# A change to a kernel

A Trainium2 kernel in raw Bass for eight cores. Each change is traced through the code before it is run; then its result is given, and at the end why.

## The inputs

From the reference program:

~~~python
D_MODEL = 1024
BATCH = 8
SEQ = 2048
DEPTH = 1
CHUNK = 64
HEAD_DIM = 64
D_FF = 2816
EPS = 1e-6
NEG_INF = -1e30
H_A = 8
KV_A = 2
G_A = H_A // KV_A
WINDOW_A = 128
BACK_A = WINDOW_A // CHUNK
H_B = 8
BACK_B = 8
REL_CLIP = 128
N_REL = 2 * REL_CLIP + 1
QA = H_A * HEAD_DIM
KVA = KV_A * HEAD_DIM
QB = H_B * HEAD_DIM
D_IN = QA + 2 * KVA + 3 * QB
SPLITS = (QA, QA + KVA, QA + 2 * KVA, QA + 2 * KVA + QB, QA + 2 * KVA + 2 * QB)
D_MIX = QA + QB
N_MOD = 9
kernel_name = "hybrid_chunk_causal_swa_sink_relbias_macaron"
def setup_inputs(seed: int = 0) -> dict:
    key = jax.random.key(seed)
    ks = jax.random.split(key, 32)
    f32 = jnp.float32
    def w(k, shape, fan_in, mult=1.0):
        return jax.random.normal(k, shape, f32) * (mult * fan_in ** -0.5)
    def gain(k, n):
        return 1.0 + 0.05 * jax.random.normal(k, (DEPTH, n), f32)
    def bias(k, n):
        return 0.02 * jax.random.normal(k, (DEPTH, n), f32)
    return {
        "x": jax.random.normal(ks[0], (BATCH, SEQ, D_MODEL), f32),
        "c": jax.random.normal(ks[1], (BATCH, D_MODEL), f32),
        "w_ada": w(ks[2], (DEPTH, D_MODEL, N_MOD * D_MODEL), D_MODEL, 0.3),
        "b_ada": bias(ks[3], N_MOD * D_MODEL),
        "g_pre_ffn1": gain(ks[4], D_MODEL),
        "w_gate1": w(ks[5], (DEPTH, D_MODEL, D_FF), D_MODEL),
        "w_up1": w(ks[6], (DEPTH, D_MODEL, D_FF), D_MODEL),
        "w_down1": w(ks[7], (DEPTH, D_FF, D_MODEL), D_FF),
        "g_post_ffn1": gain(ks[8], D_MODEL),
        "g_pre_mix": gain(ks[9], D_MODEL),
        "w_in": w(ks[10], (DEPTH, D_MODEL, D_IN), D_MODEL),
        "b_in": bias(ks[11], D_IN),
        "sinks_a": jax.random.normal(ks[12], (DEPTH, H_A), f32),
        "rel_bias_b": 0.5 * jax.random.normal(ks[13], (DEPTH, H_B, N_REL), f32),
        "g_grp_a": gain(ks[14], QA),
        "g_grp_b": gain(ks[15], QB),
        "w_out": w(ks[16], (DEPTH, D_MIX, D_MODEL), D_MIX),
        "b_out": bias(ks[17], D_MODEL),
        "g_post_mix": gain(ks[18], D_MODEL),
        "g_pre_ffn2": gain(ks[19], D_MODEL),
        "w_gate2": w(ks[20], (DEPTH, D_MODEL, D_FF), D_MODEL),
        "w_up2": w(ks[21], (DEPTH, D_MODEL, D_FF), D_MODEL),
        "w_down2": w(ks[22], (DEPTH, D_FF, D_MODEL), D_FF),
        "g_post_ffn2": gain(ks[23], D_MODEL),
    }
~~~

## The kernel

This version passes the check below. Parts that the changes do not touch are left out, as marked.

~~~python
import numpy as np
import concourse.bass as bass
import concourse.mybir as mybir
from contextlib import ExitStack
from concourse.bass_utils import run_bass_kernel_spmd
F32 = mybir.dt.float32
BF16 = mybir.dt.bfloat16
AF = mybir.ActivationFunctionType
ALU = mybir.AluOpType
D = 1024
SEQ = 2048
DFF = 2816
NJ = DFF // 128
TPH = 8
NFIRST = 7
EPS = 1e-6
class Tally:
    def __init__(self):
        self.now = {}
        self.value = {}
    def up(self, name, key, by):
        self.now[name] = self.now.get(name, 0) + by
        self.value[(name,) + key] = self.now[name]
class Dry:
    def then_inc(self, *a):
        return self
    def emit(self, *a, **k):
        return self
# ... lines 29 to 31 left out
    def __init__(self, engine, sems):
        self.engine = engine
        self.sems = sems
        self.seen = {}
    def wait_ge(self, name, value):
        if self.engine is not None and self.seen.get(name, 0) < value:
            self.seen[name] = value
            self.engine.wait_ge(self.sems[name], value)
def _win_perm():
    QA0, KA0, VA0, QB0, KB0, VB0 = 0, 512, 640, 768, 1280, 1792
    idx = []
    for g in range(4):
        for kv in range(2):
            h = kv * 4 + g
            idx += list(range(QA0 + h * 64, QA0 + (h + 1) * 64))
    idx += list(range(QB0, QB0 + 512)) + list(range(KB0, KB0 + 512)) + list(range(VB0, VB0 + 512))
    idx += list(range(KA0, KA0 + 128)) + list(range(VA0, VA0 + 128))
    return np.array(idx, dtype=np.int64)
HORDER = [0, 2, 4, 6, 1, 3, 5, 7]
# ... lines 51 to 66 left out
def build_nc(stage=3, dbg=False):
    nc = bass.Bass("TRN2", target_bir_lowering=False)
    def din(name, shape, dt=F32):
        return nc.dram_tensor(name, list(shape), dt, kind="ExternalInput")
# ... lines 71 to 90 left out
    out_d = nc.dram_tensor("out", [SEQ, D], F32, kind="ExternalOutput").ap()
    ggd = nc.dram_tensor("gg_rows", [3, 8, 128], F32, kind="Internal").ap()
    es = ExitStack()
    def sb(name, shape, dt):
        return es.enter_context(nc.sbuf_tensor(name, list(shape), dt))
    X = sb("X", [128, TPH, D], F32)
    HT = sb("HT", [128, 8, 1024], BF16)
    R1 = sb("R1", [128, 11264], F32)
    R2 = sb("R2", [128, 11264], F32)
    RING = sb("RING", [128, 3, 8, 512], BF16)
    KAP = sb("KAP", [128, 512], BF16)
    KBP = sb("KBP", [128, 4, 512], BF16)
    VAP = sb("VAP", [128, 4, 130], BF16)
    VBP = sb("VBP", [128, 4, 520], BF16)
    GG = sb("GG", [128, 1024], F32)
    EA = sb("EA", [128, 2, 8, 128], BF16)
    EB = sb("EB", [128, 2, 8, 128], BF16)
    FAR = sb("FAR", [128, 16], F32)
    XH = sb("XH", [128, 2, 1024], F32)
    SG = sb("SG", [128, 2, 512], F32)
    COLA = sb("COLA", [128, 80], F32)
    COLB = sb("COLB", [128, 69], F32)
    MODT = COLA[:, 0:72]
    ADOT = sb("ADOT", [128, 72], F32)
    GMOD = sb("GMOD", [128, 3, 8], F32)
    IDENT = sb("IDENT", [128, 128], F32)
    IDENTB = sb("IDENTB", [128, 128], BF16)
    YB = sb("YB", [128, 1024], BF16)
    GC = sb("GC", [128, 8], F32)
    SC = sb("SC", [128, 8], BF16)
    NHALF = sb("NHALF", [128, 2], F32)
    EXPS = sb("EXPS", [128, 16], F32)
    EPSC = sb("EPSC", [128, 1], F32)
    SINK = sb("SINK", [128, 8], F32)
    ST = sb("ST", [128, 128], F32)
    BHL = sb("BHL", [128, 1664], BF16)
    ONES = sb("ONES", [128, 128], BF16)
    PSALL = es.enter_context(nc.psum_tensor("psall", [128, 8, 512], F32))
    PS = [PSALL[:, i, :] for i in range(8)]
    PSB = PSALL[:].bitcast(BF16)
    GT = YB[0:8, 0:256].bitcast(F32)
    SCB = KBP[:, 0:2, :].rearrange("p a b -> p (a b)")
    SCW = KBP[:, 2:4, :].rearrange("p a (b m) -> p (a b) m", m=128)
    JNK = SG[:].bitcast(BF16)[:, 0, :]
    HTB = HT[:].rearrange("p k t -> p (k t)")
    HTF = HTB.bitcast(F32)
    VECA = HTF[0:80, 3072:3200]
    VECB = HTF[0:69, 3200:3328]
    BROW0 = HTF[0:1, 0:1664]
    BLO0 = HTB[0:1, 4096:4096 + 1664]
    XHB = XH[:].bitcast(BF16)
    R1b = R1[:].bitcast(BF16)
    R2b = R2[:].bitcast(BF16)
    RINGF = RING[:].bitcast(F32).rearrange("p s k c -> p s (k c)")
    SG1B = SG[:].bitcast(BF16)[:, 1, :]
    XBUF = [XHB[:, 0, 0:1024], XHB[:, 1, 0:1024], YB[:], SG1B]
    WOUT = R1b[:, 14336:22528].rearrange("p (i k c) -> p i k c", i=2, c=512)
    ADAB = [R1b[:, a:a + 4096].rearrange("p (k c) -> p k c", c=512) for a in (3072, 11264, 7168, 18432)]
    AT = R1b.rearrange("p (b j t) -> p b j t", b=2, t=512)
    WD = R2b.rearrange("p (j t) -> p j t", t=1024)
    QAT = R2b[:, 0:4096].rearrange("p (g t) -> p g t", t=1024)
    QBT = R2b[:, 4096:8192].rearrange("p (g t) -> p g t", t=1024)
    KBT = R2b[:, 8192:12288].rearrange("p (g t) -> p g t", t=1024)
    KAT = R2b[:, 12288:13312]
    VA = R2b[:, 13312:14352].rearrange("p (t e) -> p t e", e=130)
    VB = R2b[:, 14352:18512].rearrange("p (t e) -> p t e", e=520)
    PT = [R1b[:, 11264 + i * 1024:12288 + i * 1024] for i in range(3)]
    PT += [R2b[:, 18512 + i * 1024:19536 + i * 1024] for i in range(3)]
    NPT = 5
    C_PSQ, C_PR, C_FSQ, C_FR, C_ON, C_OR, C_DEN, C_SQRT = 0, 16, 24, 32, 40, 56, 72, 104
# ... lines 161 to 163 left out
    def done(name, *key):
        tallies[live[0]].up(name, key, 1)
        return sems.get(name), 1
    def landed(name, *key):
        tallies[live[0]].up(name, key, 16)
        return sems.get(name), 16
    def at(name, *key):
        return name, tallies[0].value[(name,) + key] if live[0] else 0
    def gu_order(n):
        o = [(g, jj, 0) for g in range(n) for jj in range(2)] + [(g, jj, 1) for g in range(n) for jj in range(2)]
        return o + [(g, jj, tb) for g in range(n, 11) for jj in range(2) for tb in range(2)]
# ... lines 175 to 177 left out
    ORDER = [[gu_order(7), rest], [gu_order(2), rest]]
    def made(hf, f, j, tb):
        g, jj = divmod(j, 2)
        if f == 1 and tb == 0 and g < NFIRST + 3:
            return "part_u", hf, g, jj
        if f == 1 and tb == 1 and g < NFIRST:
            g += 11
        return "mul", hf, f, ORDER[hf][f].index((g, jj, tb))
# ... lines 186 to 188 left out
    def add(item, slot=None):
        if slot is None:
            slot = cycle[0]
            cycle[0] = (slot + 1) % 3
        ring.append(item)
        slot_of[item] = slot
        before_in_slot[item] = holder.get(slot)
        holder[slot] = item
    for hf in range(2):
# ... lines 198 to 215 left out
    def rbuf(slot):
        if slot < 3:
            return RING[:, slot, :, :]
        if slot >= 8:
            return ADAB[slot - 6]
        return R2b[:, (slot - 3) * 4096:(slot - 2) * 4096].rearrange("p (k c) -> p k c", c=512)
    def in_ring(item):
        return "ring%d" % slot_of[item], item
    def by_dma(hf, s, t):
        return hf == 1 and s < 2 and t < TPH - 1
    def xbuf_of(s, t):
        return t % 2 if s else 2 + t % 2
    def turned(hf, s, t):
        return ("flip%d" % xbuf_of(s, t) if by_dma(hf, s, t) else "turned"), hf, s, t
    def evac(hf, i, g, tb):
        n = {0: 1, 1: 5, 2: 9, 4: 0}[i] + g + 13 * tb
        return ("evac_a" if n % 2 == 0 else "evac_d"), hf, i, g, tb
    TRIO = ((0, QAT, 48, "qa"), (1, QBT, 52, "qb"), (2, KBT, 56, "kb"))
    LATE_PARTS = 14
    def weighted(kind, ko):
        return kind == "A" or ko >= -1
    class Plan:
        def __init__(self, hf):
            self.pairs, self.first = [], []
            for m in range(TPH):
                M = hf * TPH + m
                self.first.append(len(self.pairs))
                self.pairs += [(m, "A", ko) for ko in (-1, 0) if M + ko >= 0]
                self.pairs += [(m, "B", ko) for ko in (-4, -3, -2, -1, 0) if M + ko >= 0]
            self.n = len(self.pairs)
            self.first.append(self.n)
            self.place, self.tenant, turn, holder = [], [], 0, {}
            for s, (m, kind, ko) in enumerate(self.pairs):
                i = NPT if ko == -4 else turn % NPT
                turn += ko != -4
                self.place.append(i)
                self.tenant.append(holder.get(i))
                holder[i] = s
            self.todo = {e: [] for e in ("pe", "act", "dve", "pool", "dma")}
            self.info = {}
            self.hf = hf
            self.describe(hf)
            self.order = {e: [] for e in self.todo}
            self.bank = {}
            self.run()
        def step(self, engine, name, length, after, rank=3, banks=0, frees=None):
            self.info[name] = (engine, length, [a for a in after if a is not None], rank, banks, frees)
            self.todo[engine].append(name)
        def describe(self, hf):
            step, first, n = self.step, self.first, self.n
            fills = [("proj", i, g, 1) for i in range(3) for g in range(4)] + [("proj", 4, 0, 1)]
            fills += [("va", 4, 5), ("va", 6, 7)] + [("vb", t) for t in range(4, TPH)]
            parts = [("part", g, jj, p) for g in range(NFIRST + 3) for jj in range(2) for p in range(2)]
            self.fills, self.parts = fills, parts
            item_of = {}
            for f in fills:
                item_of[f] = (("win", f[1], 0) if f[1] < 3 else ("win", 4, 1)) if f[0] == "proj" else ("win", 4 if f[0] == "va" else 3, 1)
            for f in parts:
                item_of[f] = ("gu", f[1])
            items = [("win", i, 0) for i in range(3)] + [("win", 4, 1), ("win", 3, 1)] + [("gu", g) for g in range(NFIRST + 3)]
# ... lines 276 to 298 left out
            for f in parts:
                mods = [(w, m) for w in ("mod_a", "mod_d") for m in range(4)]
                step("pe", f, 1.73, [("landed", item_of[f])] + mods, 3, 1)
                g, jj, p = f[1:]
                if p == 0:
                    step("act", ("tanh", g, jj), 0.61, [f, prev], 1)
                    step("dve", ("part_g", g, jj), 0.7, [("tanh", g, jj)], 1, 0, f)
                else:
                    step("dve", ("part_u", g, jj), 0.7, [f, ("part_g", g, jj)], 1, 0, f)
                    prev = ("part_u", g, jj)
            for s, (m, kind, ko) in enumerate(self.pairs):
                need = []
                if m >= 4:
                    need += [("evac", 0 if kind == "A" else 1, g, 1) for g in range(4)]
                if m + ko >= 4:
                    need += [("evac", 4, 0, 1)] if kind == "A" else [("evac", 2, g, 1) for g in range(4)]
                step("pe", ("score", s), 0.44, need, 2, 2)
                old = self.tenant[s]
                step("act", ("exp", s), 1.25 if ko == -4 else 1.06, [("score", s), None if old is None else ("pv", old)], 0, 0, ("score", s))
                need = [("exp", s)]
                if weighted(kind, ko):
                    step("dve", ("weigh", s), 0.71, [("exp", s)], 0)
                    need = [("weigh", s)]
                if m + ko >= 4:
                    need.append(("evac", "va", (m + ko) // 2 * 2, (m + ko) // 2 * 2 + 1) if kind == "A" else ("evac", "vb", m + ko))
                if s == first[m] and m:
                    need.append(("fin", m - 1))
                step("pe", ("pv", s), 0.29, need, 1)
            for m in range(TPH):
                step("dve", ("fin", m), 2.6, [("pv", first[m + 1] - 1), ("back", m - 2) if m >= 2 else None], 0)
                step("dve", ("onsq", m), 1.5, [("fin", m)], 1)
                step("pool", ("onroot", m), 1.1, [("onsq", m)], 0)
                step("dve", ("scale", m), 1.05, [("onroot", m), ("turn", m - 1) if m else None], 0)
                step("pe", ("turn", m), 0.46, [("scale", m)], 0, 1)
                step("dve", ("oht", m), 1.25, [("turn", m)], 0, 0, ("turn", m))
                for hh in range(2):
                    step("pe", ("out", m, hh), 1.95, [("oht", m)], 0, 1)
                    step("act", ("osq", m, hh), 0.82, [("out", m, hh)], 0)
                    step("dve", ("ogate", m, hh), 0.72, [("osq", m, hh)], 0, 0, ("out", m, hh))
                step("pool", ("oroot", m), 1.4, [("osq", m, 1)], 0)
                step("dve", ("oadd", m), 1.3, [("ogate", m, 1), ("oroot", m)], 0)
                step("act", ("fsq", m), 1.28, [("oadd", m)], 1)
                step("pool", ("froot", m), 1.1, [("fsq", m)], 0)
                step("dve", ("pre", m), 0.78, [("froot", m)], 0)
                step("pe", ("back", m), 0.46, [("pre", m)], 0, 2)
                step("act", ("mod_a", m), 1.85, [("back", m)], 0, 0, ("back", m, "a"))
                step("dve", ("mod_d", m), 1.38, [("back", m)], 0, 0, ("back", m, "d"))
        def run(self):
            info, n = self.info, self.n
            end = {}
            free_at = {e: 0.0 for e in self.todo}
            hop = {"pe": 0.15, "act": 0.12, "dve": 0.12, "pool": 0.12, "dma": 1.5}
            pool = {b: 0.0 for b in range(5)}
            opened = [False]
            done_fills = [0]
            parts_from = [None]
            now = 0.0
            left = sum(len(v) for v in self.todo.values())
            def ready(name):
                t = 0.0
                for a in info[name][2]:
                    if a not in end:
                        return None
                    t = max(t, end[a] + (hop[info[a][0]] if info[a][0] != info[name][0] else 0.0))
                return t
            def choose(kind, banks):
                idle = [b for b in sorted(pool) if pool[b] <= now + 1e-9]
                if kind == "score":
                    pairs = [[b, b + 1] for b in idle if b + 1 in idle]
                    return min(pairs, key=lambda v: (v[0] % 2, max(pool[v[0]], pool[v[1]])), default=None)
                if len(idle) < banks:
                    return None
                idle.sort(key=lambda b: ((b ^ 1) in idle and b < 4, pool[b]))
                return sorted(idle[:banks])
            def next_score():
                return min([v[1] for v in self.todo["pe"] if v[0] == "score"], default=n)
            def worth(engine, name, t):
                rank = info[name][3]
                if engine != "pe":
                    return (rank + t, t)
                s = next_score()
                if name in self.fills:
                    k = self.fills.index(name)
                    behind = k < 13 and k + 1 < 14.0 * (s + 1) / self.first[4]
                    return (1.5 if behind else 3, t)
                if name in self.parts:
                    k = self.parts.index(name)
                    if parts_from[0] is None:
                        parts_from[0] = s
                    share = (s - parts_from[0]) / max(1, n - parts_from[0])
                    behind = s < n and k < (len(self.parts) - LATE_PARTS) * share
                    if s < n and k >= len(self.parts) - LATE_PARTS + 2:
                        return None
                    return (1.5 if behind else 3, t)
                return (rank, t)
            while left:
                issued = False
                for engine in self.todo:
                    if free_at[engine] > now + 1e-9:
                        continue
                    best = None
                    seen = set()
                    for name in self.todo[engine]:
                        kind = "fill" if name in self.fills else name[0]
                        if engine in ("pe", "pool", "dma") and kind in seen and kind in ("score", "pv", "fill", "part", "load", "wd", "landed", "turn", "out", "back"):
                            continue
                        seen.add(kind)
# ... lines 406 to 449 left out
    PLAN = [Plan(0), Plan(1)]
    def kv_from(hf, m, ko):
        mk = m + ko
        if mk >= 0:
            return KAT[:, mk * 128:(mk + 1) * 128], [KBT[:, j, mk * 128:(mk + 1) * 128] for j in range(4)], VA[:, mk, :], VB[:, mk, :]
        pk = 4 + mk
        return KAP[:, pk * 128:(pk + 1) * 128], [KBP[:, j, pk * 128:(pk + 1) * 128] for j in range(4)], VAP[:, pk, :], VBP[:, pk, :]
    def head(kind, a, i):
        return 4 * a + i if kind == "A" else 8 + 2 * i + a
    def wd_free(hf, f, q):
        if f == 1:
            return [("pv", hf, PLAN[hf].n - 1)] + ([("kv%d" % i,) for i in range(4)] if hf == 0 else [])
        if hf == 1:
            return [("down", 0, 1, TPH - 1, 1)]
        return [("up", 0, 0, [i for i, o in enumerate(ORDER[0][0]) if o[0] == 3 + q // 2][-1])] if q < 10 else []
    def pe_program(e, w):
        drained = {}
        def claim(b):
            for ev in drained.pop(b, ()):
                w.wait_ge(*at(*ev))
        def ht_wait(hf, s, ts):
            for t in ts:
                if hf == 0 and s == 0:
                    t = max(t, 3)
                w.wait_ge(*at("mod_a", hf, s, t))
                w.wait_ge(*at("mod_d", hf, s, t))
        def back(hf, s, t, xb, b0, b1):
            w.wait_ge(*at("scaled", hf, s, t))
            claim(b0)
            claim(b1)
            ins = None
            for k in range(8):
                bk, c0 = (b1, (k - 4) * 128) if k >= 4 else (b0, k * 128)
                ins = e.transpose(out=PSB[:, bk, c0:c0 + 128], in_=XBUF[xb][:, k * 128:(k + 1) * 128], identity=IDENTB[:])
            ins.then_inc(*done("turned", hf, s, t))
            drained[b0] = [("mod_d", hf, s, t)]
            drained[b1] = [("mod_a", hf, s, t)]
        def gg_row(s, bank):
            w.wait_ge(*at("gcol", s))
            claim(bank)
            e.transpose(out=PS[bank][0:8, 0:128], in_=GC[:], identity=IDENT[:]).then_inc(*done("ggt", s))
            drained[bank] = [("gt", s)]
        def gu(hf, f, hooks):
            s = 2 * f
            for i, (g, jj, tb) in enumerate(ORDER[hf][f]):
# ... lines 495 to 507 left out
                for k in range(8):
                    ins = e.matmul(PS[bU][:], lhsT=rb[:, k, 256 + jj * 128:256 + (jj + 1) * 128],
                                   rhs=HT[:, k, tb * 512:(tb + 1) * 512], start=(k == 0), stop=(k == 7))
                ins.then_inc(*done("up", hf, f, i))
                drained[bG] = [("silu", hf, f, i)]
                drained[bU] = [("mul", hf, f, i)]
# ... lines 514 to 550 left out
        for t in range(4):
            w.wait_ge(*at("scaled", 0, 0, t))
            ins = None
            for k in range(8):
                ins = e.transpose(out=PSB[:, k // 2, (k % 2) * 512 + t * 128:(k % 2) * 512 + (t + 1) * 128],
                                  in_=XBUF[t][:, k * 128:(k + 1) * 128], identity=IDENTB[:])
            ins.then_inc(*done("turned", 0, 0, t))
        for b in range(4):
            drained[b] = [("mod_d" if b % 2 == 0 else "mod_a", 0, 0, 3)]
# ... lines 560 to 569 left out
        def first_hooks(i):
            if i == 11:
                back(0, 0, 4, 0, 6, 7)
            if i == 12:
                back(0, 0, 5, 1, 6, 7)
                back(0, 0, 6, 2, 6, 7)
            if i == 13:
                back(0, 0, 7, 0, 6, 7)
            if i == 21:
                gg_row(0, 7)
        def second_hooks(i):
            if i == 3:
                back(1, 0, 7, 0, 6, 7)
        def proj(hf, i, g, tb, bank):
            item = ("win", hf, i, tb if i >= 3 else 0)
            w.wait_ge(*at(*in_ring(item)))
            ht_wait(hf, 1, range(tb * 4, tb * 4 + 4))
            claim(bank)
            for k in range(8):
                ins = e.matmul(PS[bank][:], lhsT=rbuf(slot_of[item])[:, k, g * 128:(g + 1) * 128],
                               rhs=HT[:, k, tb * 512:(tb + 1) * 512], start=(k == 0), stop=(k == 7))
            ins.then_inc(*done("proj", hf, i, g, tb))
            drained[bank] = [evac(hf, i, g, tb)]
            spent[item] = ("proj", hf, i, g, tb)
        def proj_v(hf, t, bank):
# ... lines 595 to 600 left out
            for k in range(8):
                e.matmul(PS[bank][:], lhsT=HT[:, k, t * 128:(t + 1) * 128], rhs=rbuf(slot_of[item])[:, k, 0:512],
                         start=(k == 0), stop=False)
            e.matmul(PS[bank][:], lhsT=ONES[:, :], rhs=BHL[:, 0:512], start=False, stop=True).then_inc(*done("projv", hf, t))
            drained[bank] = [("vb", hf, t)]
            spent[item] = ("projv", hf, t)
        def proj_va(hf, t, bank, c0):
# ... lines 608 to 617 left out
            e.matmul(PS[bank][:, c0:c0 + 128], lhsT=ONES[:, :], rhs=BHL[:, 512:640], start=False,
                     stop=True).then_inc(*done("projva", hf, t))
            drained[bank] = [("va", hf, t)]
            spent[item] = ("projva", hf, t)
        def part(hf, g, jj, p, bank):
            item = ("gu", hf, 1, g)
            w.wait_ge(*at(*in_ring(item)))
            ht_wait(hf, 2, range(4))
            claim(bank)
            for k in range(8):
                ins = e.matmul(PS[bank][:], lhsT=rbuf(slot_of[item])[:, k, p * 256 + jj * 128:p * 256 + (jj + 1) * 128],
                               rhs=HT[:, k, 0:512], start=(k == 0), stop=(k == 7))
            ins.then_inc(*done("part", hf, g, jj, p))
            drained[bank] = [("part_g" if p == 0 else "part_u", hf, g, jj)]
            spent[item] = ("part", hf, g, jj, p)
        def turn(hf, m, bank):
            w.wait_ge(*at("oscaled", hf, m))
            claim(bank)
            for k in range(8):
                ins = e.transpose(out=PSB[:, bank, k * 128:(k + 1) * 128], in_=YB[:, k * 128:(k + 1) * 128], identity=IDENTB[:])
            ins.then_inc(*done("oturned", hf, m))
            drained[bank] = [("oht", hf, m)]
        def out_proj(hf, m, hh, bank):
            w.wait_ge(*at("wo%d" % hh, hf))
            w.wait_ge(*at("oht", hf, m))
            claim(bank)
            for k in range(8):
                e.matmul(PS[bank][:], lhsT=HT[:, k, m * 128:(m + 1) * 128], rhs=WOUT[:, hh, k, :], start=(k == 0), stop=False)
            e.matmul(PS[bank][:], lhsT=ONES[:, :], rhs=BHL[:, 640 + hh * 512:640 + (hh + 1) * 512], start=False,
                     stop=True).then_inc(*done("oproj", hf, m, hh))
            drained[bank] = [("ogate", hf, m, hh)]
        def score(hf, s, banks):
            m, kind, ko = PLAN[hf].pairs[s]
            ka, kb, va, vb = kv_from(hf, m, ko)
# ... lines 652 to 674 left out
            else:
                for j in range(4):
                    for r in range(2):
                        rows = slice(r * 64, r * 64 + 64)
                        ins = e.matmul(PS[banks[r]][:, j * 128:(j + 1) * 128], lhsT=kb[j][rows, :], rhs=QBT[rows, j, tl],
                                       start=True, stop=True)
            ins.then_inc(*done("score", hf, s))
            for r in range(2):
                drained[banks[r]] = [("exp", hf, s)]
        def pv(hf, s):
            m, kind, ko = PLAN[hf].pairs[s]
            ka, kb, va, vb = kv_from(hf, m, ko)
# ... lines 687 to 699 left out
            for r in range(2):
                for i in range(4):
# ... lines 702 to 706 left out
                    fresh.discard(bk)
            ins.then_inc(*done("pv", hf, s))
            if s == PLAN[hf].first[m + 1] - 1:
                for b in (5, 6, 7):
# ... lines 711 to 749 left out
        for hf in range(2):
            gu(hf, 0, first_hooks if hf == 0 else second_hooks)
            def before(t):
                if hf == 0 and t == 2:
                    gg_row(1, 7)
            def after(t):
                if t >= 1 and not by_dma(hf, 1, t - 1):
                    back(hf, 1, t - 1, (t - 1) % 2, 4, 5)
# ... lines 758 to 761 left out
    def act_program(e, w):
        junk = []
        def square(src, col, event, n=32.0, width=1024):
            if junk:
                w.wait_ge(*at(*junk.pop()))
            junk.append(event)
            return e.activation(out=JNK[:, 0:width], in_=src, func=AF.Square, scale=1.0 / n, accum_out=ST[:, col:col + 1])
        def shifted(s, k):
            return MODT[:, 3 * s * 8 + k:3 * s * 8 + k + 1], GMOD[:, s, k:k + 1]
        def mod_ready(s):
            w.wait_ge(*at("gmod", s))
            w.wait_ge(*at("modt", 3 * s, 0))
            w.wait_ge(*at("modt", 3 * s, 1))
        def mod(hf, s, t, b1):
            mod_ready(s)
            w.wait_ge(*at(*turned(hf, s, t)))
            for k in range(4, 8):
                sh, gm = shifted(s, k)
                tile = HT[:, k, t * 128:(t + 1) * 128]
                ins = e.activation(out=tile, in_=tile if by_dma(hf, s, t) else PSB[:, b1, (k - 4) * 128:(k - 3) * 128],
                                   func=AF.Identity, bias=sh, scale=gm)
            ins.then_inc(*done("mod_a", hf, s, t))
        def gu(hf, f, hooks):
            for i in range(len(ORDER[hf][f])):
                hooks(i)
                w.wait_ge(*at("gate", hf, f, i))
                if i >= 2:
                    w.wait_ge(*at("mul", hf, f, i - 2))
                elif f == 1:
                    w.wait_ge(*at("part_u", hf, NFIRST + 2, 1))
                if i % 2 == 0 and junk:
                    w.wait_ge(*at(*junk.pop()))
                e.activation(out=SG[:, i % 2, :], in_=PS[(i % 3) * 2][:], func=AF.Silu).then_inc(*done("silu", hf, f, i))
        def down(hf, f, after):
            n = len(ORDER[hf][f])
            w.wait_ge(*at("mul", hf, f, n - 1))
            for t in range(TPH):
                b0 = 0 if t % 2 == 0 else 2
                w.wait_ge(*at("down", hf, f, t, 1))
                if junk:
                    w.wait_ge(*at(*junk.pop()))
                junk.append(("psq", hf, f, t))
                e.activation(out=JNK.rearrange("p (a b) -> p a b", a=2), in_=PSALL[:, b0:b0 + 2, :], func=AF.Square,
                             scale=1.0 / 32, accum_out=ST[:, C_PSQ + t:C_PSQ + t + 1]).then_inc(*done("psq", hf, f, t))
                after(t)
# ... lines 807 to 821 left out
        mod_ready(0)
        w.wait_ge(*at("turned", 0, 0, 3))
        w.wait_ge(*at("c19"))
        for k in (2, 3, 6, 7):
# ... lines 826 to 829 left out
        def front(t, i):
            w.wait_ge(*at("xf%d" % t))
            w.wait_ge(*at("mul", 0, 0, (i - 1) // 2 * 2))
            square(X[:, t, :], C_FSQ + t, ("fsq", 0, 0, t)).then_inc(*done("fsq", 0, 0, t))
# ... lines 834 to 847 left out
        def second_hooks(i):
            if i == 3:
                mod(1, 0, 7, 7)
        def proj_evac(hf, i, g, tb, bank):
            w.wait_ge(*at("proj", hf, i, g, tb))
            dst, col = {0: (QAT, 48), 1: (QBT, 52), 2: (KBT, 56), 4: (KAT, 60)}[i]
            dst = KAT[:, tb * 512:(tb + 1) * 512] if i == 4 else dst[:, g, tb * 512:(tb + 1) * 512]
            e.activation(out=dst, in_=PS[bank][:], func=AF.Identity, bias=COLB[:, col + g:col + g + 1],
                         scale=1.0).then_inc(*done(*evac(hf, i, g, tb)))
        def exponent(hf, s, banks):
            w.wait_ge(*at("score", hf, s))
            old, pt = PLAN[hf].tenant[s], PT[PLAN[hf].place[s]]
            if old is not None:
                w.wait_ge(*at("pv", hf, old))
            src = PSALL[:, banks[0]:banks[1] + 1:banks[1] - banks[0], :]
            if PLAN[hf].pairs[s][2] == -4:
# ... lines 864 to 871 left out
        def tanh(hf, g, jj, bank):
            w.wait_ge(*at("part", hf, g, jj, 0))
            if (g, jj) != (0, 0):
                w.wait_ge(*at("part_u", hf, g - 1 + jj, 1 - jj))
            e.activation(out=SG[:, 1, :], in_=PS[bank][:], func=AF.Tanh, scale=0.5).then_inc(*done("tanh", hf, g, jj))
        def v_evac(hf, t, bank):
            w.wait_ge(*at("projv", hf, t))
            e.copy(out=VB[:, t, :].rearrange("p (h e) -> p h e", e=65)[:, :, 0:64],
                   in_=PS[bank][:].rearrange("p (h d) -> p h d", d=64)).then_inc(*done("vb", hf, t))
# ... lines 881 to 915 left out
        for hf in range(2):
# ... lines 917 to 928 left out
            def after(t):
                if t < TPH - 1:
                    w.wait_ge(*at("added", hf, 0, t))
                    square(X[:, t, :], C_FSQ + t, ("fsq", hf, 1, t)).then_inc(*done("fsq", hf, 1, t))
                if t >= 1:
                    mod(hf, 1, t - 1, 5)
# ... lines 935 to 937 left out
            def after_last(t):
                if hf == 0:
                    item = ("xp", t // 2)
                    w.wait_ge(*at(*in_ring(item)))
                    square(RINGF[:, slot_of[item], (t % 2) * 1024:(t % 2) * 1024 + 1024], C_FSQ + t,
                           ("fsq", 1, 0, t)).then_inc(*done("fsq", 1, 0, t))
                    if t >= 1:
                        mod(1, 0, t - 1, 5)
            down(hf, 1, after_last)
    def dve_program(e, w):
        def mod(hf, s, t, b0):
            w.wait_ge(*at("gmod", s))
            w.wait_ge(*at("modt", 3 * s, 1))
            w.wait_ge(*at(*turned(hf, s, t)))
            for k in range(4):
                tile = HT[:, k, t * 128:(t + 1) * 128]
                ins = e.tensor_scalar(out=tile, in0=tile if by_dma(hf, s, t) else PSB[:, b0, k * 128:(k + 1) * 128],
                                      scalar1=GMOD[:, s, k:k + 1], scalar2=MODT[:, 3 * s * 8 + k:3 * s * 8 + k + 1],
                                      op0=ALU.mult, op1=ALU.add)
            ins.then_inc(*done("mod_d", hf, s, t))
        def scale(hf, s, t, src, xb):
            w.wait_ge(*at("froot", hf, s, t))
            e.tensor_scalar(out=XBUF[xb], in0=src, scalar1=ST[:, C_FR + t:C_FR + t + 1], scalar2=None,
                            op0=ALU.mult).then_inc(*done("scaled", hf, s, t))
        def make_gmod(s):
            w.wait_ge(*at("colb"))
            w.wait_ge(*at("modt", 3 * s + 1, 1))
            e.scalar_tensor_tensor(out=GMOD[:, s, :], in0=MODT[:, (3 * s + 1) * 8:(3 * s + 1) * 8 + 8], scalar=1.0,
                                   in1=COLB[:, 8 * s:8 * s + 8], op0=ALU.add, op1=ALU.mult).then_inc(*done("gmod", s))
        def gg_col(s, wgt):
            gi = 3 * s + 2
            if s:
                w.wait_ge(*at("ggt", s - 1))
            w.wait_ge(*at("modt", gi, 1))
            e.scalar_tensor_tensor(out=GC[:], in0=MODT[:, gi * 8:gi * 8 + 8], scalar=wgt, in1=COLB[:, 24 + 8 * s:32 + 8 * s],
                                   op0=ALU.mult, op1=ALU.mult).then_inc(*done("gcol", s))
        def gt(s, bank):
            w.wait_ge(*at("ggt", s))
            if s:
                w.wait_ge(*at("ggd%d" % (s - 1)))
            else:
                w.wait_ge(*at("turned", 0, 0, 6))
            e.tensor_copy(out=GT, in_=PS[bank][0:8, 0:128]).then_inc(*done("gt", s))
        def dots(i, hh, half):
# ... lines 982 to 995 left out
        def gu(hf, f, hooks):
            for i, (g, jj, tb) in enumerate(ORDER[hf][f]):
                hooks(i)
                w.wait_ge(*at("silu", hf, f, i))
                w.wait_ge(*at("up", hf, f, i))
                e.tensor_tensor(out=AT[:, tb, g % 11 * 2 + jj, :], in0=SG[:, i % 2, :], in1=PS[(i % 3) * 2 + 1][:],
                                op=ALU.mult).then_inc(*done("mul", hf, f, i))
        def down(hf, f, before, after):
            for t in range(TPH):
# ... lines 1005 to 1008 left out
                if f == 0 and t >= 2:
                    w.wait_ge(*at(*turned(hf, 1, t - 2)))
                if f == 0 and t < 2 and hf == 0:
                    w.wait_ge(*at("turned", 0, 0, 5 + 2 * (1 - t)))
                if f == 1 and t < 2:
                    w.wait_ge(*at("turned", hf, 2, 6 + t))
                if f == 0 and t == 0 and hf == 1:
                    w.wait_ge(*at("turned", 1, 0, 7))
                e.tensor_tensor(out=XH[:, t % 2, :].rearrange("p (a b) -> p a b", a=2), in0=PSALL[:, b0:b0 + 2, :],
                                in1=GG[:].rearrange("p (a b) -> p a b", a=2), op=ALU.mult).then_inc(*done("gated", hf, f, t))
# ... lines 1019 to 1035 left out
        for t in range(4):
# ... lines 1037 to 1039 left out
            e.tensor_scalar(out=XBUF[t], in0=X[:, t, :], scalar1=ST[:, C_FR + t:C_FR + t + 1], scalar2=None,
                            op0=ALU.mult).then_inc(*done("scaled", 0, 0, t))
        e.memset(ONES[:], 0.0).then_inc(*done("ones0"))
        w.wait_ge(*at("ones0"))
# ... lines 1044 to 1058 left out
        w.wait_ge(*at("modt", 0, 1))
        w.wait_ge(*at("turned", 0, 0, 3))
        w.wait_ge(*at("c19"))
        for k in (0, 1, 4, 5):
# ... lines 1063 to 1067 left out
        def front(t, xb, free):
            if free is not None:
                w.wait_ge(*at("turned", 0, 0, free))
            scale(0, 0, t, X[:, t, :], xb)
        def first_hooks(i):
# ... lines 1073 to 1094 left out
        def second_hooks(i):
            if i == 3:
                mod(1, 0, 7, 6)
        def proj_evac(hf, i, g, tb, bank):
            w.wait_ge(*at("proj", hf, i, g, tb))
            dst, col = {0: (QAT, 48), 1: (QBT, 52), 2: (KBT, 56), 4: (KAT, 60)}[i]
            dst = KAT[:, tb * 512:(tb + 1) * 512] if i == 4 else dst[:, g, tb * 512:(tb + 1) * 512]
            e.tensor_scalar(out=dst, in0=PS[bank][:], scalar1=COLB[:, col + g:col + g + 1], scalar2=None,
                            op0=ALU.add).then_inc(*done(*evac(hf, i, g, tb)))
        def va_evac(hf, t, bank, c0, wait_t):
            w.wait_ge(*at("projva", hf, wait_t))
            e.tensor_copy(out=VA[:, t, :].rearrange("p (h e) -> p h e", e=65)[:, :, 0:64],
                          in_=PS[bank][:, c0:c0 + 128].rearrange("p (h d) -> p h d", d=64)).then_inc(*done("va", hf, t))
# ... lines 1108 to 1120 left out
        def part_g(hf, g, jj, bank):
            w.wait_ge(*at("tanh", hf, g, jj))
            e.scalar_tensor_tensor(out=SG[:, 1, :], in0=SG[:, 1, :], scalar=1.0, in1=PS[bank][:], op0=ALU.add,
                                   op1=ALU.mult).then_inc(*done("part_g", hf, g, jj))
        def part_u(hf, g, jj, bank):
            w.wait_ge(*at("part", hf, g, jj, 1))
            w.wait_ge(*at("part_g", hf, g, jj))
            e.scalar_tensor_tensor(out=AT[:, 0, g * 2 + jj, :], in0=SG[:, 1, :], scalar=0.5, in1=PS[bank][:], op0=ALU.mult,
                                   op1=ALU.mult).then_inc(*done("part_u", hf, g, jj))
        def finalize(hf, m):
            c = C_DEN + (m % 2) * 16
            w.wait_ge(*at("pv", hf, PLAN[hf].first[m + 1] - 1))
            w.wait_ge(*at("exps"))
            w.wait_ge(*at(*(("turned", hf, 2, m - 2) if m >= 2 else turned(hf, 1, 6 + m))))
            for bk, i0, nh in ((5, 0, 7), (6, 7, 7), (7, 14, 2)):
                ov = PS[bk][:, 0:nh * 65].rearrange("p (h e) -> p h e", e=65)
# ... lines 1137 to 1148 left out
        def mixer(hf):
            mix = PLAN[hf]
            if hf == 0:
                w.wait_ge(*at("table"))
                e.memset(EB[64:128, 0, :, 0:64], 0.0).then_inc(*done("tabclear"))
            w.wait_ge(*at("down", hf, 0, TPH - 1, 1))
            e.memset(PT[NPT][0:64, :].rearrange("p (h q) -> p h q", q=128)[:, :, 64:128], 0.0).then_inc(*done("unseen", hf))
            for t in range(4):
# ... lines 1157 to 1229 left out
        for hf in range(2):
            gu(hf, 0, first_hooks if hf == 0 else second_hooks)
            def before(t):
                if hf != 0:
                    return
                for n, half in {0: ((0, 0), (0, 1), (1, 0)), 7: ()}.get(t, ((t + 1, 0),)):
                    dots(5 + n // 2, n % 2, half)
                if t == 2:
                    gt(1, 7)
                if t == 6:
                    make_gmod(2)
            def after(t):
                if hf == 0 and t < 7:
                    dots(5 + (t + 1) // 2, (t + 1) % 2, 1)
                    if t == 0:
                        gg_col(1, 1.0)
                    if t == 6:
                        gg_col(2, 0.5)
                if t < TPH - 1:
                    scale(hf, 1, t, X[:, t, :], t % 2)
                if t >= 1:
                    mod(hf, 1, t - 1, 4)
# ... lines 1252 to 1254 left out
            def after_last(t):
                if hf == 0:
                    item = ("xp", t // 2)
                    w.wait_ge(*at(*in_ring(item)))
                    xb = 2 + t % 2 if t < 7 else 0
                    if t in (2, 3, 4, 5, 6):
                        w.wait_ge(*at(*turned(1, 0, t - 2)))
                    scale(1, 0, t, RINGF[:, slot_of[item], (t % 2) * 1024:(t % 2) * 1024 + 1024], xb)
                    if t % 2 == 1:
                        spent[item] = ("scaled", 1, 0, t)
                    if t >= 1:
                        mod(1, 0, t - 1, 4)
            down(hf, 1, lambda t: None, after_last)
    def pool_program(e, w):
# ... lines 1269 to 1293 left out
        def wd_piece(hf, f, q):
            for ev in wd_free(hf, f, q):
                w.wait_ge(*at(*ev))
            e.dma_start(out=WD[:, 2 * q:2 * q + 2, :], in_=wd_d[f][q]).then_inc(*landed("wd%d" % q, hf, f))
        def root(c, c3, n, key):
            e.tensor_scalar(out=ST[:, c3:c3 + n], in0=ST[:, c:c + n], scalar1=EPS, scalar2=None,
                            op0=ALU.add).then_inc(*done("rooteps", *key))
            w.wait_ge(*at("nhalf"))
            w.wait_ge(*at("rooteps", *key))
            e.tensor_tensor(out=ST[:, c3:c3 + n], in0=ST[:, c3:c3 + n], in1=NHALF[:, 0:n], op=ALU.pow).then_inc(*done(*key))
        def froot(hf, s, t):
            w.wait_ge(*at("fsq", hf, s, t))
            root(C_FSQ + t, C_FR + t, 1, ("froot", hf, s, t))
        def proot(hf, f, t):
            w.wait_ge(*at("psq", hf, f, t))
            root(C_PSQ + t, C_PR + t, 1, ("proot", hf, f, t))
# ... lines 1310 to 1335 left out
        def mixer(hf):
            mix = PLAN[hf]
            w.wait_ge(*at("down", hf, 0, TPH - 1, 1))
            e.memset(VA.rearrange("p t (h e) -> p t h e", e=65)[:, :, :, 64:65], 1.0)
            e.memset(VB.rearrange("p t (h e) -> p t h e", e=65)[:, :, :, 64:65], 1.0).then_inc(*done("vones", hf))
# ... lines 1341 to 1364 left out
        def gu(hf, f, extra):
            order = ORDER[hf][f]
            for i, (g, jj, tb) in enumerate(order):
                if all(o[0] != g for o in order[i + 1:]):
                    if nxt[0] < len(ring):
                        load()
                    for q in extra.get(g, ()):
                        wd_piece(hf, f, q)
        for hf in range(2):
# ... lines 1374 to 1385 left out
            gu(hf, 1, {NFIRST + 7: range(7, 11)})
            for t in range(TPH):
                proot(hf, 1, t)
                if hf == 0:
                    froot(1, 0, t)
                    if t % 2 == 1:
                        load()
    def sp_program(e, w):
        def gg_store(s):
            w.wait_ge(*at("gt", s))
            e.dma_start(out=ggd[s], in_=GT).then_inc(*landed("ggd%d" % s))
        def gg_load(hf, s):
            w.wait_ge(*at("ggd%d" % s))
            e.dma_start(out=GG[:], in_=ggd[s].rearrange("a b -> (a b)").partition_broadcast(128)).then_inc(*landed("gg", hf, s))
        def flip(s, t, read):
            w.wait_ge(*at(*read))
            w.wait_ge(*at("scaled", 1, s, t))
            e.dma_start_transpose(out=HT[:, :, t * 128:(t + 1) * 128],
                                  in_=XBUF[xbuf_of(s, t)]).then_inc(*landed(*turned(1, s, t)))
        e.dma_start(out=IDENT[:], in_=ident_d).then_inc(*landed("c0"))
        e.dma_start(out=VECA[0:72, :], in_=bada_d).then_inc(*landed("c1"))
        e.dma_start(out=VECA[72:80, :], in_=c_d).then_inc(*landed("c2"))
        e.dma_start(out=VECB[0:24, :], in_=gpre_d).then_inc(*landed("c3"))
        e.dma_start(out=VECB[24:48, :], in_=gpost_d).then_inc(*landed("c4"))
        e.dma_start(out=VECB[48:61, :], in_=bqk_d).then_inc(*landed("c5"))
        e.dma_start(out=VECB[61:69, :], in_=ggrp_d).then_inc(*landed("c6"))
        e.dma_start(out=BROW0, in_=brow_d).then_inc(*landed("c7"))
        e.dma_start(out=SINK[:], in_=sinks_d.partition_broadcast(128)).then_inc(*landed("c8"))
        e.dma_start(out=FAR[:, 0:8], in_=rbfar_d.partition_broadcast(128)).then_inc(*landed("c9"))
        w.wait_ge(*at("blo0"))
        e.dma_start(out=BHL[1:2, :], in_=BLO0).then_inc(*landed("c19"))
        gg_store(0)
        gg_load(0, 0)
        gg_store(1)
        for hf in range(2):
            if hf == 1:
                for t in range(TPH - 1):
                    flip(1, t, ("up", 1, 0, len(ORDER[1][0]) - 1))
            w.wait_ge(*at("gated", hf, 0, TPH - 1))
            gg_load(hf, 1)
            if hf == 0:
                gg_store(2)
                w.wait_ge(*at(*evac(0, 4, 0, 1)))
                e.dma_start(out=KAP[:], in_=KAT[:, 512:1024]).then_inc(*landed("kv0"))
                for j in range(4):
                    w.wait_ge(*at(*evac(0, 2, j, 1)))
                w.wait_ge(*at("dot", 8, 1, 3))
# ... lines 1433 to 1436 left out
                w.wait_ge(*at("vb", 0, 7))
                e.dma_start(out=VBP[:], in_=VB[:, 4:8, :]).then_inc(*landed("kv3"))
            w.wait_ge(*at("ogate", hf, TPH - 1, 1))
            gg_load(hf, 2)
            for t in range(TPH):
                r = (hf * TPH + t) * 128
                w.wait_ge(*at("added", hf, 1, t))
                e.dma_start(out=out_d[r:r + 128, :], in_=X[:, t, :]).then_inc(*landed("o%d" % t, hf))
                if hf == 0 and t < TPH - 1:
                    flip(0, t, ("up", 0, 1, len(ORDER[0][1]) - 1))
                if hf == 0:
                    w.wait_ge(*at("o%d" % t, hf))
                    e.dma_start(out=X[:, t, :], in_=x_d[(TPH + t) * 128:(TPH + t + 1) * 128, :]).then_inc(*landed("xl%d" % t))
            if hf == 0:
                w.wait_ge(*at("gated", 0, 1, TPH - 1))
                gg_load(1, 0)
        for t in range(TPH):
            w.wait_ge(*at("o%d" % t, 1))
    for program in (pe_program, act_program, dve_program, pool_program, sp_program):
        program(Dry(), Waits(None, None))
    for name in tallies[0].now:
        sems[name] = es.enter_context(nc.semaphore("s_" + name))
# ... lines 1459 to 1461 left out
        def _(e):
            pe_program(e, Waits(e, sems))
        @block.scalar
        def _(e):
            act_program(e, Waits(e, sems))
        @block.vector
        def _(e):
            dve_program(e, Waits(e, sems))
        @block.gpsimd
        def _(e):
            pool_program(e, Waits(e, sems))
        @block.sync
        def _(e):
            sp_program(e, Waits(e, sems))
# ... lines 1476 to 1479 left out
_NC_CACHE = {}
# ... lines 1481 to 1499 left out
    def cols(w, n):
        return np.ascontiguousarray(w.reshape(8, 128, w.shape[1] // n, n).transpose(2, 1, 0, 3))
    def gu(a, b):
        return np.ascontiguousarray(np.concatenate([cols(f(inp[a])[0], 256), cols(f(inp[b])[0], 256)], axis=3))
    def down(a):
        return np.ascontiguousarray(f(inp[a])[0].reshape(11, 2, 128, 1024).transpose(0, 2, 1, 3))
# ... lines 1506 to 1527 left out
def kernel(stage=3, **inputs):
    in_maps = _prep_inputs(inputs)
    if stage not in _NC_CACHE:
        _NC_CACHE[stage] = build_nc(stage)
    nc = _NC_CACHE[stage]
    res = run_bass_kernel_spmd(nc, in_maps, core_ids=list(range(8)))
    out = np.stack([np.asarray(r["out"], dtype=np.float32) for r in res.results], axis=0)
    return out
~~~

## The check

Each version is built for the chip and then run in the instruction-level simulator with its race detector on. The run must end, and the outputs must be finite and agree with the reference within bounds. A version can fail by a data race, a semaphore race, a deadlock, NaN or inf, wrong values, a read of memory that it has not written, or a refusal by the build. The simulator fills memory that was never written with NaN and refuses most reads of bytes that still belong to an earlier tile.

## Change 1, to the kernel above

~~~diff
--- before.py
+++ after.py
@@ -222,7 +222,7 @@
     def in_ring(item):
         return "ring%d" % slot_of[item], item
     def by_dma(hf, s, t):
-        return hf == 1 and s < 2 and t < TPH - 1
+        return (hf, s) != (0, 0) and s < 2 and t < TPH - 1
     def xbuf_of(s, t):
         return t % 2 if s else 2 + t % 2
     def turned(hf, s, t):
@@ -231,7 +231,7 @@
         n = {0: 1, 1: 5, 2: 9, 4: 0}[i] + g + 13 * tb
         return ("evac_a" if n % 2 == 0 else "evac_d"), hf, i, g, tb
     TRIO = ((0, QAT, 48, "qa"), (1, QBT, 52, "qb"), (2, KBT, 56, "kb"))
-    LATE_PARTS = 14
+    PACE = [(14, True, 3, 14, 0.5), (8, False, 3, 14, 0.0)]
     def weighted(kind, ko):
         return kind == "A" or ko >= -1
     class Plan:
@@ -254,6 +254,7 @@
             self.todo = {e: [] for e in ("pe", "act", "dve", "pool", "dma")}
             self.info = {}
             self.hf = hf
+            self.early, self.held, self.values, self.late, self.weight = PACE[hf]
             self.describe(hf)
             self.order = {e: [] for e in self.todo}
             self.bank = {}
@@ -312,7 +313,7 @@
                     need += [("evac", 0 if kind == "A" else 1, g, 1) for g in range(4)]
                 if m + ko >= 4:
                     need += [("evac", 4, 0, 1)] if kind == "A" else [("evac", 2, g, 1) for g in range(4)]
-                step("pe", ("score", s), 0.44, need, 2, 2)
+                step("pe", ("score", s), 0.34 if kind == "A" else 0.42, need, 2, 2)
                 old = self.tenant[s]
                 step("act", ("exp", s), 1.25 if ko == -4 else 1.06, [("score", s), None if old is None else ("pv", old)], 0, 0, ("score", s))
                 need = [("exp", s)]
@@ -323,7 +324,7 @@
                     need.append(("evac", "va", (m + ko) // 2 * 2, (m + ko) // 2 * 2 + 1) if kind == "A" else ("evac", "vb", m + ko))
                 if s == first[m] and m:
                     need.append(("fin", m - 1))
-                step("pe", ("pv", s), 0.29, need, 1)
+                step("pe", ("pv", s), 0.25, need, 1)
             for m in range(TPH):
                 step("dve", ("fin", m), 2.6, [("pv", first[m + 1] - 1), ("back", m - 2) if m >= 2 else None], 0)
                 step("dve", ("onsq", m), 1.5, [("fin", m)], 1)
@@ -347,7 +348,7 @@
             info, n = self.info, self.n
             end = {}
             free_at = {e: 0.0 for e in self.todo}
-            hop = {"pe": 0.15, "act": 0.12, "dve": 0.12, "pool": 0.12, "dma": 1.5}
+            hop = {"pe": 0.28, "act": 0.12, "dve": 0.12, "pool": 0.12, "dma": 1.5}
             pool = {b: 0.0 for b in range(5)}
             opened = [False]
             done_fills = [0]
@@ -375,19 +376,21 @@
             def worth(engine, name, t):
                 rank = info[name][3]
                 if engine != "pe":
-                    return (rank + t, t)
+                    return (rank * self.weight + t, t)
                 s = next_score()
                 if name in self.fills:
                     k = self.fills.index(name)
-                    behind = k < 13 and k + 1 < 14.0 * (s + 1) / self.first[4]
-                    return (1.5 if behind else 3, t)
+                    if s < self.first[4]:
+                        due = k < self.early * (s + 1) / self.first[4]
+                        return (1.5, t) if due else None if self.held else (3, t)
+                    return (1.5 if k < 13 else self.values, t)
                 if name in self.parts:
                     k = self.parts.index(name)
                     if parts_from[0] is None:
                         parts_from[0] = s
                     share = (s - parts_from[0]) / max(1, n - parts_from[0])
-                    behind = s < n and k < (len(self.parts) - LATE_PARTS) * share
-                    if s < n and k >= len(self.parts) - LATE_PARTS + 2:
+                    behind = s < n and k < (len(self.parts) - self.late) * share
+                    if s < n and k >= len(self.parts) - self.late + 2:
                         return None
                     return (1.5 if behind else 3, t)
                 return (rank, t)
@@ -1397,11 +1400,11 @@
         def gg_load(hf, s):
             w.wait_ge(*at("ggd%d" % s))
             e.dma_start(out=GG[:], in_=ggd[s].rearrange("a b -> (a b)").partition_broadcast(128)).then_inc(*landed("gg", hf, s))
-        def flip(s, t, read):
+        def flip(hf, s, t, read):
             w.wait_ge(*at(*read))
-            w.wait_ge(*at("scaled", 1, s, t))
+            w.wait_ge(*at("scaled", hf, s, t))
             e.dma_start_transpose(out=HT[:, :, t * 128:(t + 1) * 128],
-                                  in_=XBUF[xbuf_of(s, t)]).then_inc(*landed(*turned(1, s, t)))
+                                  in_=XBUF[xbuf_of(s, t)]).then_inc(*landed(*turned(hf, s, t)))
         e.dma_start(out=IDENT[:], in_=ident_d).then_inc(*landed("c0"))
         e.dma_start(out=VECA[0:72, :], in_=bada_d).then_inc(*landed("c1"))
         e.dma_start(out=VECA[72:80, :], in_=c_d).then_inc(*landed("c2"))
@@ -1416,11 +1419,11 @@
         e.dma_start(out=BHL[1:2, :], in_=BLO0).then_inc(*landed("c19"))
         gg_store(0)
         gg_load(0, 0)
-        gg_store(1)
         for hf in range(2):
-            if hf == 1:
-                for t in range(TPH - 1):
-                    flip(1, t, ("up", 1, 0, len(ORDER[1][0]) - 1))
+            for t in range(TPH - 1):
+                flip(hf, 1, t, ("up", hf, 0, len(ORDER[hf][0]) - 1))
+            if hf == 0:
+                gg_store(1)
             w.wait_ge(*at("gated", hf, 0, TPH - 1))
             gg_load(hf, 1)
             if hf == 0:
@@ -1443,7 +1446,7 @@
                 w.wait_ge(*at("added", hf, 1, t))
                 e.dma_start(out=out_d[r:r + 128, :], in_=X[:, t, :]).then_inc(*landed("o%d" % t, hf))
                 if hf == 0 and t < TPH - 1:
-                    flip(0, t, ("up", 0, 1, len(ORDER[0][1]) - 1))
+                    flip(1, 0, t, ("up", 0, 1, len(ORDER[0][1]) - 1))
                 if hf == 0:
                     w.wait_ge(*at("o%d" % t, hf))
                     e.dma_start(out=X[:, t, :], in_=x_d[(TPH + t) * 128:(TPH + t + 1) * 128, :]).then_inc(*landed("xl%d" % t))
~~~

### Trace

1. Hunks in order.
 - `by_dma`: now also true for (hf, s) = (0, 1), t = 0..6. Touches semaphores `flip0`/`flip1`, `XBUF[0/1]`, HT, banks 4 and 5.
 - `PACE` replaces `LATE_PARTS`; `Plan` takes five numbers per half.
 - Score, pv and `hop["pe"]` lengths: planner estimates only.
 - `worth`: rank weight off PE, and a new rule for fills that can return `None`.
 - `flip` takes `hf`.
 - SP loop: flips of s = 1 in both halves; `gg_store(1)` moves behind the first half's flips.
 - The `flip(1, 0, t, ...)` call is rewritten for the new signature.

2. Names. `turned(0,1,t)` gives `"flip%d" % xbuf_of(1,t)`, so t = 0,2,4,6 use `flip0` and t = 1,3,5 use `flip1`. The producer is `landed(*turned(hf, s, t))` in `flip`, called with (0,1,t). The tally keys are recorded in SP program order: `flip0` reaches 16, 32, 48, 64 in the first half, then 80 onward for (1,1,t). `flip1` reaches 48, then continues. Every printed consumer of this stage (`mod` on both engines, the wait in `down`, `finalize`) calls `turned(...)`. The literal `("turned", 0, 0, ..)` waits concern s = 0, where `by_dma(0,0,t)` stays false. The PE still makes `turned(0,1,7)`. Parts of `down` and `finalize` are left out; no unseen literal is assumed.

3. Could HT be overwritten while the PE still reads it? `flip(hf, 1, t, ("up", hf, 0, len(ORDER[hf][0]) - 1))` waits for the last up-matmul of the first feed-forward. The Trainium skill's tensor-engine page says matmuls start and complete in program order, so all earlier reads of HT by that pass are done. The `down` matmuls read AT and WD. Earlier writers of HT (`mod_a`, `mod_d` of s = 0) were awaited by the PE before those reads. The overlay `BLO0` was read by the `c19` DMA, whose completion was awaited before HT was first filled. Closed.

4. Who writes `XBUF[t%2]` while the flip reads it? `scale(0,1,t)` writes it and increments `scaled`, which `flip` awaits. The next writer of the same XH row is the `gated` instruction of t+2, preceded by `w.wait_ge(*at(*turned(hf, 1, t - 2)))`. At t = 2 that is `flip0` ≥ 16, at t = 7 it is `flip1` ≥ 48. `finalize` at m = 0 waits for `turned(0,1,6)`, `flip0` ≥ 64, and at m = 1 for the PE's `turned(0,1,7)`. Each reuse has its line.

5. Is there a semaphore race on `flip0`? The second DMA on it, t = 2, waits for `scaled(0,1,2)`. On the Vector engine that follows `gated` of t = 2, which waited `flip0` ≥ 16. Thus only one DMA per semaphore is in flight and 16 means a full landing. The DMA page's warning about two in-flight DMAs sharing one semaphore is met. `flip0` and `flip1` DMAs may overlap, but all transposes are issued from SP, one stream in that page's terms. Between halves, (1,1,0) waits for the second half's last up-matmul, far behind every first-half consumer.

6. In-place modulation. `mod` uses `tile if by_dma(...)` as input and output. The Scalar engine takes k = 4..7 and the Vector engine k = 0..3, disjoint columns, each after the full flip count. Source and destination coincide exactly, with no partial overlap. Operands are bf16 SBUF with [P,1] scalars. PE consumers wait on both through `ht_wait`. The transpose moves bf16 values unchanged, 128 by 1024 per tile, so dtype and partition constraints hold.

7. PSUM. In the first half, `back(0,1,t-1,...)` on banks 4 and 5 is now skipped for t-1 = 0..6 through `not by_dma`. What do later users see? `drained[4]` and `drained[5]` keep their feed-forward events until the next `claim`, which pops and waits on them. The closing lines for t = 7 are left out; the bookkeeping in `claim` is per bank and independent of how many `back` calls preceded. No `mod` reads these banks for t ≤ 6.

8. Does moving `gg_store(1)` create a cycle? SP now reaches it after flip 6, needing `scaled(0,1,6)`. Anything on the Vector engine before that which waits for `ggd1` would deadlock. `gt(1)` at t = 2 waits for `ggt` and `ggd0`; `ggd0` comes from `gg_store(0)`, before the flips. `gg_col(1)` and `gg_col(2)` wait for `ggt` only. `gt(2)` needs `ggd1`, but needs `gcol 2` first, made in `after(6)`; neither the printed remainder of `after(6)` nor `before(7)` calls `gt(2)`, and the call itself is unprinted. Flip 6 needs `scale(0,1,6)`, right after `gg_col(2)`. No cycle is shown.

9. GT lies in `YB[0:8, 0:256]` and must survive from t = 2 until the later store. The s = 1 scales use `XBUF[0/1]`, not YB. The next GT write waits for `ggd1`. `gg_load(0,1)` waits for `ggd1` and for `gated(0,0,7)`. The body of `dots` is left out, so its scratch cannot be checked here.

10. SP progress at the front: flip 0 waits for `up` and then for `scaled(0,1,0)`. The first `gated` needs GG, loaded by `gg_load(0,0)` beforehand. `mod(0,1,0)` comes in `after(1)` behind `scale(0,1,1)`, and `gated` of t = 2 waits for flip 0, whose inputs are already made. The chain moves forward for each t.

11. Planner, first half. Pair counts for m = 0..3 are 2, 4, 5, 6, so `first[4]` = 17. A fill is due when k < 14(s+1)/17: s = 0 permits k = 0, s = 8 permits k ≤ 7, s = 16 permits k ≤ 13. Fills not due return `None`. Can this stall? Scores 0..16 have m < 4 and none needs a tb = 1 evacuation; their pv steps need no late V either. When s = 17 the branch returns a rank for every fill. `None` was already a possible result for parts; part of `run` is left out.

12. Second half: early 8, held False, so fills always have a rank. `weight` 0.0 orders other engines by ready time. Every chosen step still has its predecessors finished in `ready`, so the order follows a feasible run. PE kinds stay in order through `seen`. Scores hold adjacent pairs, and a single free bank among five remains for a fill.

13. Does a changed order expose memory? `drained` is rebuilt as the PE program is emitted, so bank waits follow whatever order is chosen. Exp reuse of PT waits for `pv(old)`. Tanh waits for the previous `part_u` on `SG[:,1]`. `oht(4)` overwrites HT tile 4: the 13 projections are required by the m = 4 scores, `va(4,5)` and `vb 4` by its pv steps, and `finalize` waits for the last pv. The same data chain covers tiles 5 to 7. The order is forced by data, not by plan ranks.

14. Weighing: every new transpose has its HT, XBUF and semaphore order closed. The riskiest new access is `flip(0,1,t)` writing HT, closed by the wait on the last `up`, with XH reuse closed by `turned(hf, 1, t - 2)`. The remaining doubt is in unprinted lines of `dots`, `run` and the tail after `down`. The forecast is a pass.

Verdict before the run: it passes the check (chance of passing: 83 in 100).

### Result

The version passed the check. It also gave the right result on a Trainium2 chip.

## Why change 1 passed

A near version deadlocked:

~~~text
DeadlockException: Deadlock detected!
simulate(): machine quiescent with 5 timeline(s) still parked — deadlock:
  Core 0: SP waits for DVE, DVE waits for SP.
  Core 0: SP is stuck at I-12305 (EventSemaphore, just before kernel.py:1399): s_gt (Sem151) is 1 and must be >= 2. DVE I-9950 (TensorCopy, kernel.py:983) would add 1, but comes 12 instructions after I-9940, where DVE is stuck; 1 more instruction would add to it.
  Core 0: DVE is stuck at I-9940 (EventSemaphore, just before kernel.py:957): s_flip0 (Sem227) is 0 and must be >= 16. SP I-12309 (DmaTransposeAnt, kernel.py:1406) would add 16, but comes 4 instructions after I-12305, where SP is stuck; 7 more instructions would add to it.
[cut]
~~~

From that version to this one:

~~~diff
--- before.py
+++ after.py
@@ -1420,8 +1420,9 @@
         gg_store(0)
         gg_load(0, 0)
-        gg_store(1)
         for hf in range(2):
             for t in range(TPH - 1):
                 flip(hf, 1, t, ("up", hf, 0, len(ORDER[hf][0]) - 1))
+            if hf == 0:
+                gg_store(1)
             w.wait_ge(*at("gated", hf, 0, TPH - 1))
             gg_load(hf, 1)
~~~

The easiest place to break was the order on SP between the new flips and `gg_store(1)`. In the first half the Vector engine's `after(1)` runs `mod(0, 1, 0, 4)`, which now waits through `turned(0, 1, 0)` for `s_flip0` to reach 16. Only afterwards does `before(2)` run `gt(1, 7)`, the second `gt` increment.

The near version left `gg_store(1)` ahead of the loop. Its `w.wait_ge(*at("gt", s))` needs `s_gt` ≥ 2, so SP stopped at I-12305 with the count at 1. The missing increment is the TensorCopy I-9950, behind I-9940, where the Vector engine waits for `s_flip0`. The transpose that would raise it, I-12309, stands behind I-12305 on SP. Each queue waits for an instruction behind the other's wait.

In this version `if hf == 0: gg_store(1)` follows the seven flips. Flip 0 then needs only the last `up` and `scaled(0, 1, 0)`, both earlier than that `mod`, so the later flips and `gt(1, 7)` become reachable in turn. The rule comes from the code and the message: an engine's stream stops at an unmet wait, so the flip must precede any SP wait on work behind the flip's consumer. The changed version passed the simulator and gave the right result on the chip.

The trace in hindsight. Steps 8 and 10 decided it: the store's new place adds no printed cycle, and flip 0's inputs exist before `mod(0,1,0)` in `after(1)`. They do not test the old place, where the cycle lay; step 14 ranks the HT write as riskiest instead.

Step 8 is false in "`gg_col(1)` and `gg_col(2)` wait for `ggt` only": both also run `w.wait_ge(*at("modt", gi, 1))`. That leaves the conclusion intact.

Step 3's wait on `mod_a` and `mod_d` before the feed-forward matmuls rests on left-out lines of `gu`; steps 7 to 9 and 11 lean on the unprinted tail, `gt(2)` call, `dots` and `run`. The pass settles these doubts for the checked program.

To carry over. When transfers that another engine now waits for are added to an in-order queue, check every earlier wait on that queue for an increment that the other engine makes only after waiting for those transfers.
